# A change to a kernel

A Trainium2 kernel in Tile for eight cores. Each change is traced through the code before it is run; then its result is given, and at the end why.

## The inputs

From the reference program:

~~~python
D_MODEL = 1024
BATCH = 1
SEQ = 1024
DEPTH = 2
DEC_BATCH = 1
DEC_SEQ = 2048
PAST_LEN = 128
N_EVEN = (DEPTH + 1) // 2
N_ODD = DEPTH // 2
EPS = 1e-6
F32 = jnp.float32
S5_WIDTH = D_MODEL // 2
S5_GROUP = 16
S5_GROUPS = S5_WIDTH // S5_GROUP
S5_STATE = 64
DT_MIN = 1e-3
DT_MAX = 1e-1
RW_WIDTH = D_MODEL // 2
RW_HEAD = 64
RW_HEADS = RW_WIDTH // RW_HEAD
RW_LORA_W = 64
RW_LORA_A = 64
RW_LN_EPS = 64e-5
RW_SHIFTED = 3 * RW_WIDTH + RW_LORA_W + RW_LORA_A
EVEN_IN = 2 * S5_WIDTH + RW_SHIFTED + RW_WIDTH
EVEN_MIX = S5_WIDTH + RW_WIDTH
AT_HEADS = 16
AT_KV_HEADS = 4
AT_GROUP = AT_HEADS // AT_KV_HEADS
AT_HEAD_DIM = D_MODEL // AT_HEADS
AT_WINDOW = 128
AT_BLOCK = 128
AT_WIDTH = AT_HEADS * AT_HEAD_DIM
AT_KV_WIDTH = AT_KV_HEADS * AT_HEAD_DIM
ODD_IN = 2 * AT_WIDTH + 2 * AT_KV_WIDTH
NEG_INF = -1e30
kernel_name = "hybrid_s5_rwkv7_swa_encoder"
~~~

The reference program's inputs, by name, type and shape, before any split over the cores:

~~~text
x_prompt: bfloat16 [1, 1024, 1024]
x_sample: bfloat16 [1, 2048, 1024]
ev_norm: bfloat16 [1, 1024]
ev_w_in: bfloat16 [1, 1024, 3200]
s5_a_re: bfloat16 [1, 2, 32, 64]
s5_a_im: bfloat16 [1, 2, 32, 64]
s5_log_dt: bfloat16 [1, 2, 32]
s5_b_re: bfloat16 [1, 2, 32, 64, 16]
s5_b_im: bfloat16 [1, 2, 32, 64, 16]
s5_c_re: bfloat16 [1, 2, 32, 16, 64]
s5_c_im: bfloat16 [1, 2, 32, 16, 64]
s5_d: bfloat16 [1, 512]
s5_glu_w: bfloat16 [1, 512, 512]
s5_glu_b: bfloat16 [1, 512]
rw_mu: bfloat16 [1, 1664]
rw_w0: bfloat16 [1, 2, 512]
rw_w_up: bfloat16 [1, 2, 64, 512]
rw_a0: bfloat16 [1, 512]
rw_a_up: bfloat16 [1, 64, 512]
rw_k_k: bfloat16 [1, 512]
rw_k_a: bfloat16 [1, 512]
rw_r_k: bfloat16 [1, 8, 64]
rw_ln_g: bfloat16 [1, 512]
rw_ln_b: bfloat16 [1, 512]
ev_w_out: bfloat16 [1, 1024, 1024]
od_norm: bfloat16 [1, 1024]
od_w_in: bfloat16 [1, 1024, 2560]
at_q_norm: bfloat16 [1, 64]
at_k_norm: bfloat16 [1, 64]
at_sink: bfloat16 [1, 16]
od_w_out: bfloat16 [1, 1024, 1024]
~~~

## The kernel

This version passes the check below. Parts that the changes do not touch are left out, as marked.

~~~python
import math
import ml_dtypes
import numpy as np
import concourse.bass as bass
import concourse.tile as tile
from concourse import mybir
F16 = mybir.dt.float16
BF = mybir.dt.bfloat16
F32 = mybir.dt.float32
AF = mybir.ActivationFunctionType
OP = mybir.AluOpType
AX = mybir.AxisListType
RG = [list(range(8))]
# ... lines 14 to 37 left out
def _host_consts():
# ... lines 39 to 55 left out
    nm = np.zeros((128, 6, 2, 64), np.float32)
    r = sp
    for l, b in enumerate((1, 2, 4, 8, 16, 32)):
        pair = (r // (2 * b)) == (q // (2 * b))
        lo = pair & ((r // b) % 2 == 1) & ((q // b) % 2 == 0)
# ... lines 61 to 64 left out
    c["eye8"] = np.tile((sp == q).astype(np.float16)[:, None, :], (1, 8, 1))
# ... lines 66 to 70 left out
    pb = np.concatenate([np.arange(32)[::-1], np.arange(64)[::-1]])
# ... lines 72 to 90 left out
    sl = 2.0 ** (-8.0 * np.arange(1, 17) / 16)
    c["isl"] = np.tile((1 / sl)[None], (128, 1)).astype(np.float32)
    return c
SLOPES = [float(np.exp2(np.float32(-8.0 * h / 16))) for h in range(1, 17)]
def kernel(tc, ins, outs):
    nc = tc.nc
    pid = nc.partition_id()
    PE, V, S, G, Y = nc.tensor, nc.vector, nc.scalar, nc.gpsimd, nc.sync
    hc = _host_consts()
# ... lines 100 to 109 stand in the diff
            t = pc.tile(list(a.shape), dt, name="c_" + name)
            idx = tuple(slice(None) for _ in a.shape)
            Y.dma_start(out=t[idx], in_=d[idx])
            return t
        ident = const("ident")
        pa = tc.sbuf_pool(name="pa", bufs=1, side="right")
        esA = ExitStack()
        pa = esA.enter_context(pa)
# ... lines 118 to 239 stand in the diff
        TOEP = p5.tile([128, 4, 4, 512], F16, name="TOEP")
        ROT = p5.tile([128, 4, 4, 96], F32, name="ROT")
        DEC = p5.tile([128, 4, 96], F32, name="DEC")
        sel = const("sel")
        identb = pc.tile([128, 128], BF, name="identb")
        V.tensor_copy(identb[:], ident[:])
        def s5_setup():
            def T(shape, dt=F32, name="s5t"):
                return pa.tile(shape, dt, name=name)
# ... lines 249 to 255 left out
            for d in range(2):
                Y.dma_start(out=ld[d * 64:d * 64 + 64], in_=ins["s5_log_dt"][0, d].partition_broadcast(64))
# ... lines 258 to 260 left out
            for j, n in enumerate(("re", "im")):
                Y.dma_start(out=ar0[:, j], in_=ins["s5_a_" + n][0].rearrange("d g n -> g d n"))
                Y.dma_start(out=cr0[:, j], in_=ins["s5_c_" + n][0].rearrange("d g c n -> (g c) d n"))
                for d in range(2):
# ... lines 265 to 270 stand in the diff
            for j in range(2):
                tp = bank([128, 128], BF)
                PE.transpose(tp[:, 0:4], ar0[:, j].rearrange("g d n -> g (d n)"), identb[0:4, 0:4])
                PE.transpose(tp[:, 64:128], cr0[:, j].rearrange("g d n -> g (d n)"), identb[0:64, 0:64])
                V.tensor_copy(A[:, j], tp[:, 0:4])
                V.tensor_copy(C[:, j].rearrange("p g c -> p (g c)"), tp[:, 64:128])
# ... lines 277 to 353 left out
            def cm(out, pw1, v1, pw2, v2, op, n, eng):
                def pb(t):
                    return t.unsqueeze(2).to_broadcast([128, n, 16])
                def vb(t):
                    return t.unsqueeze(1).to_broadcast([128, n, 16])
                m1 = pa.tile([128, 34, 16], F32, name="m1", tag="m1" + eng, bufs=1)
                m2 = pa.tile([128, 34, 16], F32, name="m2", tag="m2" + eng, bufs=1)
                e = V if eng == "v" else G
                e.tensor_tensor(m1[:, 0:n], pb(pw1), vb(v1), OP.mult)
# ... lines 363 to 369 stand in the diff
                cm(WB[:, 1, g], P2[:, 0, g], BB[:, 1, g], P2[:, 1, g], BB[:, 0, g], OP.add, 32, e)
            for ri in range(2):
                for gh in range(2):
                    tp = bank([128, 2, 4, 128], F16)
                    for g in range(2):
                        for a in range(4):
                            PE.transpose(tp[:, g, a], WB[:, ri, gh * 2 + g, a * 8:a * 8 + 8].rearrange("p s c -> p (s c)"), ident[:])
                    (S.copy if gh else V.tensor_copy)(WST[:, ri, gh * 2:gh * 2 + 2], tp[:])
# ... lines 378 to 380 left out
            for g in range(4):
                kb = []
                for d in range(2):
                    h = slice(d * 64, d * 64 + 64)
                    o = 2 if d else 0
                    b = bank([16, 32, 16])
                    for ri in range(2):
                        PE.matmul(b[:], lhsT=BH[h, ri, g], rhs=CL[h, ri, g, o:o + 32], start=(ri == 0), stop=(ri == 1))
                    kb.append(b)
                V.tensor_tensor(dd[:, g], dd[:, g], kb[0][:, 0], OP.add)
                V.tensor_tensor(KR[:, g, 31], dd[:, g], kb[1][:, 31], OP.add)
                S.copy(KR[:, g, 0:31], kb[1][:, 0:31])
                V.tensor_copy(KR[:, g, 32:63], kb[0][:, 1:32])
            for i in range(8):
# ... lines 395 to 401 stand in the diff
                for k in range(8):
                    PE.matmul(pb[:], lhsT=hT[:, k, i * 128:(i + 1) * 128], rhs=wZ[j][:, k], start=(k == 0), stop=(k == 7))
                th = pw.tile([128, 512], F32, name="zth")
                S.activation(th[:], pb[:], AF.Tanh, scale=0.5)
                V.tensor_scalar(th[:], th[:], 0.5, 0.5, OP.mult, OP.add)
                V.tensor_tensor(zs[:, i, j], pb[:], th[:], OP.mult)
        esA.close()
        pg = es.enter_context(tc.sbuf_pool(name="pg", bufs=1, side="right", reuse_waits="tile"))
        wglu = pg.tile([128, 4, 512], BF, name="wglu")
        Y.dma_start(out=wglu[:], in_=ins["s5_glu_w"][0].rearrange("(c p) n -> p c n", p=128))
        bglu = pg.tile([1, 512], BF, name="bglu")
        Y.dma_start(out=bglu[:], in_=ins["s5_glu_b"][0].unsqueeze(0))
# ... lines 414 to 421 stand in the diff
        EM = pr.tile([128, NCH], F32, name="EM")
        YL = pr.tile([128, 24, 64], F16, name="YL")
        BV = pr.tile([128, 24, 64], F16, name="BV")
        SST = pr.tile([128, NCH, 64], F16, name="SST")
        YB = pr.tile([128, 24, 64], F16, name="YB")
        phalf = pr.tile([128, 8], F32, name="phalf")
# ... lines 428 to 432 left out
        def group(seq, t0):
# ... lines 434 to 436 left out
            xb = [bufs[b][seq] for b in range(3)]
            def win(b, tl, w, n=128):
                o = PADL + (t0 + tl) * 128 + w
                return xb[b][:, o:o + n]
            cp = bank([128, 512])
            for j, w in enumerate((0, -1, 1)):
                PE.matmul(cp[:], lhsT=dg[:, 2, min(j, 1)], rhs=win(2, 0, w, 512), start=(j == 0), stop=(j == 2))
# ... lines 444 to 449 stand in the diff
                pb = bank([128, 4, 2, 64])
                for tl in range(4):
# ... lines 452 to 458 stand in the diff
                for tl in range(2):
                    q = hf * 2 + tl
                    PE.matmul(pb[:, tl], lhsT=twla[:, q * 128:(q + 1) * 128], rhs=wl[:], start=True, stop=False)
                    PE.matmul(pb[:, tl], lhsT=ones[:], rhs=bl[:], start=False, stop=True)
# ... lines 463 to 468 stand in the diff
                PE.matmul(ex[:, :, d], lhsT=cum[:, 2 * d], rhs=sa[:, :, d * 64:(d + 1) * 64], start=True, stop=True)
                PE.matmul(ic[:, :, d], lhsT=cum[:, 2 * d + 1], rhs=sa[:, :, d * 64:(d + 1) * 64], start=True, stop=True)
            md = bank([128, 8])
            for tl in range(4):
                PE.matmul(md[:, 2 * tl:2 * tl + 2], lhsT=sa[:, tl, 0:128], rhs=half[:], start=True, stop=True)
            S.activation(EM[:, c0:c0 + 8], md[:], AF.Exp, scale=-C0)
            EA = pt.tile([128, 4, 2, 64], F32, name="EA", bufs=1)
            ER = pt.tile([128, 4, 2, 64], F32, name="ER", bufs=1)
            EB = pt.tile([128, 4, 2, 64], F32, name="EB", bufs=1)
# ... lines 478 to 483 stand in the diff
            t2 = pt.tile([128, 4, 64], F16, name="t2")
            kr = pt.tile([128, 4, 64], F16, name="kr")
            bb = pt.tile([128, 4, 64], F16, name="bb")
            st = pt.tile([128, 4, 4], F32, name="st")
            V.tensor_tensor(kk[:], k, chv(0), OP.mult)
            G.tensor_tensor(t1[:], kk[:], kk[:], OP.mult)
            V.tensor_reduce(st[:, 0], t1[:], AX.X, OP.add)
            G.tensor_scalar(st[:, 0], st[:, 0], 1e-24, None, OP.max)
            G.tensor_tensor(st[:, 1], st[:, 0], phalf[:, 0:4], OP.pow)
            V.tensor_tensor(kk[:], kk[:], st[:, 1].unsqueeze(2).to_broadcast([128, 4, 64]), OP.mult)
            V.tensor_tensor(t2[:], a, chv(1), OP.mult)
            V.tensor_tensor(t2[:], t2[:], chv(5), OP.add)
            V.tensor_tensor(kr[:], k, t2[:], OP.mult)
            V.tensor_tensor(bb[:], kk[:], a, OP.mult)
            rr = pt.tile([128, 4, 64], F32, name="rr", tag="t1", bufs=1)
            G.tensor_tensor(rr[:], r, chv(4), OP.mult)
# ... lines 500 to 505 stand in the diff
            ka = pt.tile([128, 4, 2, 64], BF, name="ka")
            def bc(q):
                return q.unsqueeze(2).to_broadcast([128, 4, 2, 64])
            for d in range(2):
                V.tensor_tensor(AM[:, :, d, 0], kk[:], EA[:, :, d], OP.mult)
                V.tensor_tensor(be[:, :, d], bb[:], EB[:, :, d], OP.mult)
                V.tensor_tensor(ka[:, :, d], kr[:], EB[:, :, d], OP.mult)
# ... lines 513 to 518 stand in the diff
                for tl in range(2):
                    q = hf * 2 + tl
# ... lines 521 to 526 stand in the diff
                    gb = bank([128, 2, 2, 2, 64])
                    dr = slice(d * 64, d * 64 + 64)
                    for tl in range(2):
                        q = hf * 2 + tl
                        for p in range(2):
                            pp = slice(p * 64, p * 64 + 64)
                            for j in range(2):
                                PE.matmul(gb[pp, tl, j], lhsT=FT[dr, q, j, pp], rhs=FT[dr, q, 2:4, pp], start=True, stop=True)
# ... lines 535 to 540 stand in the diff
            Yt = pt.tile([128, 4, 2, 64], F16, name="Yt", tag="Yt", bufs=3)
            t3 = pt.tile([128, 4, 2, 64], F16, name="t3", tag="Pn")
            for d in range(2):
# ... lines 544 to 549 stand in the diff
                for q, d, p in quad:
# ... lines 551 to 556 stand in the diff
                    for n, (q, d, p) in enumerate(quad):
                        PE.matmul(xp[p, q, d], lhsT=Yt[p, q, d], rhs=Pn[p, q, d], start=False, stop=(n == 15), skip_group_check=True)
                    X2 = pt.tile([128, 4, 2, 64], F16, name="X", tag="X", bufs=3)
                    S.copy(X2[:], xp[:])
                yp = bank([128, 4, 2, 64])
                PE.matmul(yp[:], lhsT=ident[:], rhs=Yt[:], start=True, stop=False, skip_group_check=True)
                for n, (q, d, p) in enumerate(quad):
                    PE.matmul(yp[p, q, d], lhsT=Pn[p, q, d], rhs=Yt[p, q, d], start=False, stop=(n == 15), skip_group_check=True)
# ... lines 565 to 574 stand in the diff
                for q, d, p in quad:
                    if q // 2 == hf:
                        PE.matmul(zp[p, q - 2 * hf, d], lhsT=Yt[p, q, d], rhs=AM[p, q, d], start=True, stop=True)
                if hf:
# ... lines 579 to 584 stand in the diff
                PE.matmul(mq[:, :, 0], lhsT=ident[:], rhs=eye8[:, 0:4], start=True, stop=False, skip_group_check=True)
                PE.matmul(mq[:, :, 1], lhsT=identb[:], rhs=FT[:, :, 3, pp], start=False, stop=False, skip_group_check=True)
                for q in range(4):
                    for d in range(2):
                        dr = slice(d * 64, d * 64 + 64)
# ... lines 590 to 592 left out
                V.tensor_tensor(MQ[:, c0 + p:c0 + 8:2].rearrange("p q a n -> p q (a n)"), mq[:].rearrange("p q a n -> p q (a n)"),
                                emv.unsqueeze(2).to_broadcast([128, 4, 128]), OP.mult)
                ncp = bank([128, 4, 64])
                for q in range(4):
                    for d in range(2):
                        dr = slice(d * 64, d * 64 + 64)
# ... lines 599 to 604 stand in the diff
                    pp = slice(p * 64, p * 64 + 64)
                    for d in range(2):
                        PE.matmul(yl[pp, q], lhsT=GT[pp, d, q, 1, 1], rhs=v[pp, q], start=(d == 0), stop=False)
                        PE.matmul(yl[pp, q], lhsT=GT[pp, d, q, 0, 1], rhs=nWU[pp, q, d, 1], start=False, stop=(d == 1))
            S.copy(YL[:, g0:g0 + 4], yl[:])
        def chain_init(seq):
            lo, n = (0, 16) if seq == 0 else (16, 32)
            G.memset(SST[0:64, lo], 0.0)
            G.memset(SST[64:128, lo + n - 1], 0.0)
        def chain(seq, steps):
            lo, n = (0, 16) if seq == 0 else (16, 32)
# ... lines 616 to 627 stand in the diff
                    c = 2 * (g0 + q) + p
# ... lines 629 to 644 stand in the diff
            V.tensor_tensor(YB[:, g0:g0 + n], y[:], BV[:, g0:g0 + n], OP.add)
        UU = pr.tile([128, 4, 4, 96], F16, name="UU")
        HIN = pr.tile([128, 2, 4, 96], F16, name="HIN")
        YA0 = pr.tile([96, 4, 512], F16, name="YA0")
        YAg = pr.tile([96, 32, 64], F16, name="YAg")
        def s5_main():
            for g in range(4):
                ub = bank([128, 384])
                for sq in range(2):
                    J = (32, 64)[sq]
                    o = ub[:, 0:128] if sq == 0 else ub[:, 128:384]
                    uvw = bufs[1][sq][0:64, PADL:PADL + LEN[sq]].rearrange("p (j a s) -> p a j s", a=4, s=8)
# ... lines 657 to 662 stand in the diff
                for g in range(4):
                    for a in range(4):
                        PE.matmul(b[:, g], lhsT=WST[:, ri, g, 3 - a], rhs=UU[:, g, a], start=(a == 0), stop=(a == 3))
# ... lines 666 to 671 stand in the diff
            G.tensor_tensor(T[1][:], si[:], ROT[:, 1], OP.mult)
            G.tensor_tensor(T[0][:], T[0][:], T[1][:], OP.add)
# ... lines 674 to 679 stand in the diff
            for src, dst in ((T[0], sr), (T[2], si)):
                for h, rev in ((slice(0, 64), 0), (slice(64, 128), 1)):
                    V.tensor_tensor_scan(fl(dst, h, rev), fl(DEC, h, rev), fl(src, h, rev), 0.0, OP.mult, OP.add)
            G.tensor_tensor(T[0][:], sr[:], ROT[:, 2], OP.mult)
# ... lines 684 to 694 stand in the diff
                    PE.matmul(b[:], lhsT=UU[:, g, a], rhs=TOEP[:, g, 3 - a], start=(a == 0), stop=False)
# ... lines 696 to 726 stand in the diff
            inc = 0
            for j in range(2):
                inc += cc.remote_dma_broadcast_einops(ybr[:, 1 + j], YB[:, 8 + j:24:2], remote_sem=cc.sems[1], rearrange="R t S c -> S t R c")
            cc.wait_inc(cc.sems[1], inc, acquire=[ybr[:, 1:3]])
        if DBG:
            DBG.dump("YB", YB[:])
            DBG.dump("YAg", YAg[:])
        esR.close()
        esX.close()
        pd = es.enter_context(tc.sbuf_pool(name="pd", bufs=1, reuse_waits="tile"))
        p2 = es.enter_context(tc.sbuf_pool(name="p2", bufs=2, reuse_waits="tile"))
        wo1 = pd.tile([128, 8, 1024], BF, name="wo1")
        Y.dma_start(out=wo1[:], in_=ins["ev_w_out"][0].rearrange("(c p) n -> p c n", p=128))
# ... lines 740 to 749 left out
        S.dma_start(out=wo2[:], in_=ins["od_w_out"][0].rearrange("(c p) n -> p c n", p=128))
        g2 = pd.tile([128, 1024], BF, name="g2")
        Y.dma_start(out=g2[:], in_=ins["od_norm"][0].partition_broadcast(128))
        qkb = pd.tile([128, 2, 64], BF, name="qkb")
        Y.dma_start(out=qkb[:, 0], in_=ins["at_q_norm"][0].partition_broadcast(128))
        Y.dma_start(out=qkb[:, 1], in_=ins["at_k_norm"][0].partition_broadcast(128))
        skb = pd.tile([128, 16], BF, name="skb")
        Y.dma_start(out=skb[:], in_=ins["at_sink"][0].partition_broadcast(128))
        nd = pd.tile([128, 3, 384], BF, name="nd")
        Y.dma_start(out=nd[:], in_=nc.inline_tensor(hc["nd"], name="hc_nd")[bass.ds(pid, 1)].rearrange("o p i k -> p (o i) k"))
        isl = pd.tile([128, 16], F32, name="isl")
        Y.dma_start(out=isl[:], in_=nc.inline_tensor(hc["isl"], name="hc_isl")[:, :])
        x2 = pd.tile([128, 3, 1024], BF, name="x2")
        Y.dma_start(out=x2[:, 0], in_=ins["x_prompt"][0])
        Y.dma_start(out=x2[:, 1:3], in_=ins["x_sample"][0].rearrange("(j p) d -> p j d", p=128))
# ... lines 765 to 771 left out
        for i in range(3):
            yaf = yar[:, i].rearrange("p r c -> p (r c)")
            tp = bank([128, 4, 128], F16)
# ... lines 775 to 778 left out
            gb = bank([128, 512])
# ... lines 780 to 790 left out
        for i in range(3):
            V.tensor_tensor(mix[:, i, 1], ybr[:, i].rearrange("p r c -> p (r c)"), zs[:, i, 1], OP.mult)
            tp = bank([128, 8, 128], F16)
# ... lines 794 to 799 left out
            for j in range(2):
                ob = bank([128, 512])
# ... lines 802 to 808 left out
        kvall = nc.dram_tensor("kvall", [8, 128, 1536], F16)
# ... lines 810 to 835 left out
        with tc.collective(replica_groups=RG, shared_outs=[kvall[:, :, :]], sems=1) as cc:
            inc = cc.remote_dma_broadcast_einops(kvall[:, :, :].rearrange("r p n -> p r n"), kv[:].rearrange("p i a n -> p (i a n)"), remote_sem=cc.sems[0], repeat="R p f -> S p R f")
            cc.wait_inc(cc.sems[0], inc, acquire=[kvall[:, :, :]])
        for i in range(3):
            for j in range(2):
# ... lines 841 to 845 left out
                tp = bank([128, 4, 128], F16)
# ... lines 847 to 861 left out
        for n, blk in enumerate(blocks):
# ... lines 863 to 865 left out
            tp = bank([128, 4, 128], F16)
            for h in range(4):
                PE.transpose(tp[:, h], kd[:, h].rearrange("p u n -> p (u n)"), ident[:])
            V.tensor_copy(kT[:, :, n], tp[:])
        yo = pd.tile([128, 3, 1024], BF, name="yo")
        yall = [pd.tile([128, 8, 1024], BF, name="yall%d" % i, tag=("wo1", "w2q", "w2z")[i]) for i in range(3)]
        for i in range(3):
            b0 = (0, 3, 4)[i]
# ... lines 874 to 896 stand in the diff
            V.tensor_tensor(den[:], den[:], es_[:], OP.add)
            V.reciprocal(den[:], den[:])
            og = p2.tile([128, 1024], F16, name="og")
            for j in range(2):
                of = p2.tile([128, 8, 64], F32, name="of")
                V.tensor_tensor(of[:], ob[j][:], den[:, j * 8:j * 8 + 8].unsqueeze(2).to_broadcast([128, 8, 64]), OP.mult)
                G.tensor_tensor(og[:, j * 512:(j + 1) * 512], of[:].rearrange("p h n -> p (h n)"), sz[:, i, j * 512:(j + 1) * 512], OP.mult)
            tp = bank([128, 8, 128], F16)
# ... lines 905 to 914 left out
        with tc.collective(replica_groups=RG, shared_outs=[t[:] for t in yall], sems=3) as cc:
            for i in range(3):
                inc = cc.remote_dma_broadcast_einops(yall[i][:], yo[:, i], remote_sem=cc.sems[i], repeat="R p f -> S p R f")
                cc.wait_inc(cc.sems[i], inc, acquire=[yall[i][:]])
                if i == 0:
                    dst = outs[0][0].rearrange("(r p) d -> p r d", p=128)
                else:
                    dst = outs[1][0].rearrange("(r j p) d -> j p r d", p=128, j=2)[i - 1]
                for q in range(2):
                    (S if q else Y).dma_start(out=dst[:, q * 4:q * 4 + 4], in_=yall[i][:, q * 4:q * 4 + 4])
~~~

## The check

Each version is built for the chip and then run in the instruction-level simulator with its race detector on. The run must end, and the outputs must be finite and agree with the reference within bounds. A version can fail by a data race, a semaphore race, a deadlock, NaN or inf, wrong values, a read of memory that it has not written, or a refusal by the build. The simulator fills memory that was never written with NaN and refuses most reads of bytes that still belong to an earlier tile. Tile gives a tile its slot at its first write; tiles of one tag take their slots in the order in which the code first writes them, while other ready work may be reordered; a deadlock over slots is found when the kernel is built.

## Change 1, to the kernel above

~~~diff
--- before.py
+++ after.py
@@ -100,10 +100,19 @@
     from contextlib import ExitStack
     es = ExitStack()
     with es:
-        ps = es.enter_context(tc.psum_pool(name="ps", bufs=8))
+        ps = es.enter_context(tc.psum_pool(name="ps", bufs=6))
+        pcb = es.enter_context(tc.psum_pool(name="pcb", bufs=2))
         pc = es.enter_context(tc.sbuf_pool(name="pc", bufs=1))
         def bank(shape, dt=F32):
             return ps.tile(shape, dt, name="bk")
+        def run(streams):
+            live = [[off, g] for off, g in streams]
+            while live:
+                for e in list(live):
+                    if e[0] > 0:
+                        e[0] -= 1
+                    elif next(e[1], "end") == "end":
+                        live.remove(e)
         def const(name, dt=F16):
             a = hc[name]
             d = nc.inline_tensor(a, name="hc_" + name)
@@ -118,122 +127,11 @@
         x = pa.tile([128, 3, 1024], BF, name="x")
         Y.dma_start(out=x[:, 0], in_=ins["x_prompt"][0])
         Y.dma_start(out=x[:, 1:3], in_=ins["x_sample"][0].rearrange("(j p) d -> p j d", p=128))
+        pw = es.enter_context(tc.sbuf_pool(name="pw", bufs=2))
+        esX = ExitStack()
+        px = esX.enter_context(tc.sbuf_pool(name="px", bufs=1))
         gB = pa.tile([128, 1024], BF, name="gB")
         S.dma_start(out=gB[:], in_=ins["ev_norm"][0].partition_broadcast(128))
-        W = ins["ev_w_in"][0].rearrange("(c p) n -> p c n", p=128)
-        wC = pa.tile([128, 8, 128], BF, name="wC")
-        S.dma_start(out=wC[:], in_=W[:, :, 2560:2688])
-        wA = pa.tile([128, 8, 8, 2, 64], BF, name="wA")
-        wB = pa.tile([128, 8, 8, 2, 64], BF, name="wB")
-        for n, (dst, hf, off) in enumerate(((wA, 0, 1024), (wA, 1, 1536), (wB, 0, 0), (wB, 1, 2048))):
-            raw = pa.tile([128, 8, 512], BF, name="raw", tag="raw", bufs=2)
-            (S if n % 2 else Y).dma_start(out=raw[:], in_=W[:, :, off:off + 512])
-            V.tensor_copy(dst[:, :, :, hf, :], raw[:].rearrange("p c (h n) -> p c h n", h=8))
-        wZ = []
-        for n, off in enumerate((512, 2688)):
-            raw = pa.tile([128, 8, 512], BF, name="raw", tag="raw", bufs=2)
-            (S if n % 2 else Y).dma_start(out=raw[:], in_=W[:, :, off:off + 512])
-            wZ.append(raw)
-        cum = const("cum")
-        half = const("half")
-        gmask = const("gmask")
-        nmask = const("nmask")
-        eye8 = const("eye8")
-        mu = pc.tile([128, 3], BF, name="mu")
-        for col, (off, dyn) in enumerate([(0, 64), (None, 0), (1536, 0)]):
-            pass
-        mrow = ins["rw_mu"][0]
-        V.memset(mu[:], 0.0)
-        Y.dma_start(out=mu[0:64, 0:1], in_=mrow[bass.ds(pid * 64, 64)].unsqueeze(1))
-        Y.dma_start(out=mu[64:128, 0:1], in_=mrow[bass.ds(pid * 64 + 512, 64)].unsqueeze(1))
-        Y.dma_start(out=mu[64:128, 1:2], in_=mrow[bass.ds(pid * 64 + 1024, 64)].unsqueeze(1))
-        Y.dma_start(out=mu[:, 2:3], in_=mrow[1536:1664].unsqueeze(1))
-        muf = pc.tile([128, 2, 3], F32, name="muf")
-        V.tensor_scalar(muf[:, 0], mu[:], -1.0, 1.0, OP.mult, OP.add)
-        V.tensor_scalar(muf[:, 1], mu[:], 0.5, 0.0, OP.mult, OP.add)
-        dg = pc.tile([128, 3, 2, 128], F16, name="dg")
-        for b in range(3):
-            for j in range(2):
-                V.tensor_scalar(dg[:, b, j], ident[:], muf[:, j, b:b + 1], None, OP.mult)
-        wl = pc.tile([128, 192], F16, name="wl")
-        V.memset(wl[:], 0.0)
-        wlb = pc.tile([128, 192], BF, name="wlb")
-        V.memset(wlb[:], 0.0)
-        for d in range(2):
-            Y.dma_start(out=wlb[0:64, d * 64:(d + 1) * 64], in_=ins["rw_w_up"][0, d])
-        Y.dma_start(out=wlb[64:128, 128:192], in_=ins["rw_a_up"][0])
-        V.tensor_copy(wl[:], wlb[:])
-        bl = pc.tile([1, 192], BF, name="bl")
-        for d in range(2):
-            Y.dma_start(out=bl[0:1, d * 64:(d + 1) * 64], in_=ins["rw_w0"][0, d].unsqueeze(0))
-        Y.dma_start(out=bl[0:1, 128:192], in_=ins["rw_a0"][0].unsqueeze(0))
-        ones = pc.tile([1, 128], F16, name="ones")
-        V.memset(ones[:], 1.0)
-        chb = pc.tile([128, 5, 64], BF, name="chb")
-        for j, n in enumerate(["rw_k_k", "rw_k_a", "rw_ln_g", "rw_ln_b"]):
-            Y.dma_start(out=chb[:, j], in_=ins[n][0].partition_broadcast(128))
-        Y.dma_start(out=chb[:, 4], in_=ins["rw_r_k"][0, 0].partition_broadcast(128))
-        chp = pc.tile([128, 6, 64], F16, name="chp")
-        V.tensor_copy(chp[:, 0:5], chb[:])
-        V.tensor_scalar(chp[:, 5], chb[:, 1], -1.0, 1.0, OP.mult, OP.add)
-        def chv(j, n=4):
-            return chp[:, j:j + 1, :].to_broadcast([128, n, 64])
-        zs = pc.tile([128, 3, 2, 512], F16, name="zs")
-        ss = pa.tile([128, 3], F32, name="ss")
-        rs = pa.tile([128, 3], F32, name="rs")
-        epsr = pc.tile([128, 3], F32, name="epsr")
-        G.memset(epsr[:], -0.5)
-        sqj = pa.tile([128, 1024], F16, name="sqj")
-        hT = pa.tile([128, 8, 384], F16, name="hT")
-        srcA = pa.tile([128, 8, 384], F16, name="srcA")
-        srcB = pa.tile([128, 8, 384], F16, name="srcB")
-        srcC = pa.tile([128, 384], F16, name="srcC")
-        pw = es.enter_context(tc.sbuf_pool(name="pw", bufs=2))
-        def rms(xin, gb, hTt, pool, sqj, ss, rs, tiles=(0, 1, 2)):
-            for i in tiles:
-                S.activation(sqj[:], xin[:, i], AF.Square, accum_out=ss[:, i:i + 1])
-                G.tensor_scalar(ss[:, i:i + 1], ss[:, i:i + 1], 1.0 / 1024, 1e-6, OP.mult, OP.add)
-                G.tensor_tensor(rs[:, i:i + 1], ss[:, i:i + 1], epsr[:, i:i + 1], OP.pow)
-                xn = pool.tile([128, 1024], F16, name="xn")
-                V.scalar_tensor_tensor(xn[:], xin[:, i], rs[:, i:i + 1], gb[:], OP.mult, OP.mult)
-                tp = bank([128, 8, 128], F16)
-                for k in range(8):
-                    PE.transpose(tp[:, k], xn[:, k * 128:(k + 1) * 128], ident[:])
-                S.copy(hTt[:, 0:4, i * 128:(i + 1) * 128], tp[:, 0:4])
-                V.tensor_copy(hTt[:, 4:8, i * 128:(i + 1) * 128], tp[:, 4:8])
-        rms(x, gB, hT, pw, sqj, ss, rs)
-        def proj(dst, lhs, eng):
-            pb = bank([128, 384])
-            for k in range(8):
-                PE.matmul(pb[:], lhsT=lhs(k), rhs=hT[:, k], start=(k == 0), stop=(k == 7))
-            (S.copy if eng else V.tensor_copy)(dst, pb[:])
-        proj(srcC[:], lambda k: wC[:, k], 0)
-        def two(w, k, h):
-            return w[:, k, h].rearrange("p a n -> p (a n)")
-        for h in range(8):
-            proj(srcA[:, h], lambda k: two(wA, k, h), h % 2)
-        for h in range(8):
-            proj(srcB[:, h], lambda k: two(wB, k, h), h % 2)
-        esX = ExitStack()
-        px = esX.enter_context(tc.sbuf_pool(name="px", bufs=1))
-        LEN = [1024, 2048]
-        PADL = 16
-        bufs = [[px.tile([128, PADL + n + PADL], F16, name="xb%s%d" % (b, i)) for i, n in enumerate(LEN)] for b in "ABC"]
-        for b in range(3):
-            for i, n in enumerate(LEN):
-                G.memset(bufs[b][i][:, 0:PADL], 0.0)
-                G.memset(bufs[b][i][:, PADL + n:], 0.0)
-        def inner(b, i):
-            return bufs[b][i][:, PADL:PADL + LEN[i]]
-        sl = [slice(0, 128), slice(128, 384)]
-        with tc.collective(replica_groups=RG, shared_outs=[inner(b, i) for b in range(3) for i in range(2)], sems=2) as cc:
-            for i in range(2):
-                n = [128, 256][i]
-                inc = 0
-                inc += cc.remote_dma_broadcast_einops(inner(2, i).rearrange("p (r f) -> p r f", r=8), srcC[:, sl[i]], remote_sem=cc.sems[i], repeat="R p f -> S p R f")
-                for b, sr in ((0, srcA), (1, srcB)):
-                    inc += cc.remote_dma_broadcast_einops(inner(b, i).rearrange("p (r f) -> p r f", r=8), sr[:, :, sl[i]], remote_sem=cc.sems[i], rearrange="R p S f -> S p R f")
-                cc.wait_inc(cc.sems[i], inc, acquire=[inner(b, i) for b in range(3)])
         p5 = esX.enter_context(tc.sbuf_pool(name="p5", bufs=1))
         CL = p5.tile([128, 2, 4, 34, 16], F16, name="CL")
         WST = p5.tile([128, 2, 4, 4, 128], F16, name="WST")
@@ -265,6 +163,7 @@
                     Y.dma_start(out=br0[d * 64:d * 64 + 64, j], in_=ins["s5_b_" + n][0, d].rearrange("g n c -> n g c"))
             db = T([16, 4, 16], BF, name="db")
             Y.dma_start(out=db[:], in_=ins["s5_d"][0].rearrange("(g c) -> g c", c=16).partition_broadcast(16))
+            yield
             A = T([128, 2, 4], name="A5")
             C = T([128, 2, 4, 16], name="C5")
             B = T([128, 2, 4, 16], name="B5")
@@ -363,7 +262,7 @@
                 e.tensor_tensor(m2[:, 0:n], pb(pw2), vb(v2), OP.mult)
                 e.tensor_tensor(out, m1[:, 0:n], m2[:, 0:n], op)
             for g in range(4):
-                e = "vvgv"[g]
+                e = "vgvg"[g]
                 cm(CL[:, 0, g], PR[:, 0, g], C[:, 0, g], PR[:, 1, g], C[:, 1, g], OP.subtract, 34, e)
                 cm(CL[:, 1, g], PR[:, 2, g], C[:, 0, g], PR[:, 0, g], C[:, 1, g], OP.subtract, 34, e)
                 cm(WB[:, 0, g], P2[:, 0, g], BB[:, 0, g], P2[:, 1, g], BB[:, 1, g], OP.subtract, 32, e)
@@ -395,7 +294,121 @@
                 for a in range(4):
                     o = 8 * a + i
                     (Y if a % 2 else S).dma_start(out=TOEP[i * 16:i * 16 + 16, :, a], in_=KR[:, :, o:o + 32].rearrange("p g t c -> p g (t c)"))
-        s5_setup()
+        s5s = s5_setup()
+        next(s5s)
+        W = ins["ev_w_in"][0].rearrange("(c p) n -> p c n", p=128)
+        wC = pa.tile([128, 8, 128], BF, name="wC")
+        S.dma_start(out=wC[:], in_=W[:, :, 2560:2688])
+        wA = pa.tile([128, 8, 8, 2, 64], BF, name="wA")
+        wB = pa.tile([128, 8, 8, 2, 64], BF, name="wB")
+        for n, (dst, hf, off) in enumerate(((wA, 0, 1024), (wA, 1, 1536), (wB, 0, 0), (wB, 1, 2048))):
+            raw = pa.tile([128, 8, 512], BF, name="raw", tag="raw", bufs=2)
+            (S if n % 2 else Y).dma_start(out=raw[:], in_=W[:, :, off:off + 512])
+            V.tensor_copy(dst[:, :, :, hf, :], raw[:].rearrange("p c (h n) -> p c h n", h=8))
+        wZ = []
+        for n, off in enumerate((512, 2688)):
+            raw = pa.tile([128, 8, 512], BF, name="raw", tag="raw", bufs=2)
+            (S if n % 2 else Y).dma_start(out=raw[:], in_=W[:, :, off:off + 512])
+            wZ.append(raw)
+        cum = const("cum")
+        half = const("half")
+        gmask = const("gmask")
+        nmask = const("nmask")
+        eye8 = const("eye8")
+        mu = pc.tile([128, 3], BF, name="mu")
+        for col, (off, dyn) in enumerate([(0, 64), (None, 0), (1536, 0)]):
+            pass
+        mrow = ins["rw_mu"][0]
+        V.memset(mu[:], 0.0)
+        Y.dma_start(out=mu[0:64, 0:1], in_=mrow[bass.ds(pid * 64, 64)].unsqueeze(1))
+        Y.dma_start(out=mu[64:128, 0:1], in_=mrow[bass.ds(pid * 64 + 512, 64)].unsqueeze(1))
+        Y.dma_start(out=mu[64:128, 1:2], in_=mrow[bass.ds(pid * 64 + 1024, 64)].unsqueeze(1))
+        Y.dma_start(out=mu[:, 2:3], in_=mrow[1536:1664].unsqueeze(1))
+        muf = pc.tile([128, 2, 3], F32, name="muf")
+        V.tensor_scalar(muf[:, 0], mu[:], -1.0, 1.0, OP.mult, OP.add)
+        V.tensor_scalar(muf[:, 1], mu[:], 0.5, 0.0, OP.mult, OP.add)
+        dg = pc.tile([128, 3, 2, 128], F16, name="dg")
+        for b in range(3):
+            for j in range(2):
+                V.tensor_scalar(dg[:, b, j], ident[:], muf[:, j, b:b + 1], None, OP.mult)
+        wl = pc.tile([128, 192], F16, name="wl")
+        V.memset(wl[:], 0.0)
+        wlb = pc.tile([128, 192], BF, name="wlb")
+        V.memset(wlb[:], 0.0)
+        for d in range(2):
+            Y.dma_start(out=wlb[0:64, d * 64:(d + 1) * 64], in_=ins["rw_w_up"][0, d])
+        Y.dma_start(out=wlb[64:128, 128:192], in_=ins["rw_a_up"][0])
+        V.tensor_copy(wl[:], wlb[:])
+        bl = pc.tile([1, 192], BF, name="bl")
+        for d in range(2):
+            Y.dma_start(out=bl[0:1, d * 64:(d + 1) * 64], in_=ins["rw_w0"][0, d].unsqueeze(0))
+        Y.dma_start(out=bl[0:1, 128:192], in_=ins["rw_a0"][0].unsqueeze(0))
+        ones = pc.tile([1, 128], F16, name="ones")
+        V.memset(ones[:], 1.0)
+        chb = pc.tile([128, 5, 64], BF, name="chb")
+        for j, n in enumerate(["rw_k_k", "rw_k_a", "rw_ln_g", "rw_ln_b"]):
+            Y.dma_start(out=chb[:, j], in_=ins[n][0].partition_broadcast(128))
+        Y.dma_start(out=chb[:, 4], in_=ins["rw_r_k"][0, 0].partition_broadcast(128))
+        chp = pc.tile([128, 6, 64], F16, name="chp")
+        V.tensor_copy(chp[:, 0:5], chb[:])
+        V.tensor_scalar(chp[:, 5], chb[:, 1], -1.0, 1.0, OP.mult, OP.add)
+        def chv(j, n=4):
+            return chp[:, j:j + 1, :].to_broadcast([128, n, 64])
+        zs = pc.tile([128, 3, 2, 512], F16, name="zs")
+        ss = pa.tile([128, 3], F32, name="ss")
+        rs = pa.tile([128, 3], F32, name="rs")
+        epsr = pc.tile([128, 3], F32, name="epsr")
+        G.memset(epsr[:], -0.5)
+        sqj = pa.tile([128, 1024], F16, name="sqj")
+        hT = pa.tile([128, 8, 384], F16, name="hT")
+        srcA = pa.tile([128, 8, 384], F16, name="srcA")
+        srcB = pa.tile([128, 8, 384], F16, name="srcB")
+        srcC = pa.tile([128, 384], F16, name="srcC")
+        def rms(xin, gb, hTt, pool, sqj, ss, rs, tiles=(0, 1, 2)):
+            for i in tiles:
+                S.activation(sqj[:], xin[:, i], AF.Square, accum_out=ss[:, i:i + 1])
+                G.tensor_scalar(ss[:, i:i + 1], ss[:, i:i + 1], 1.0 / 1024, 1e-6, OP.mult, OP.add)
+                G.tensor_tensor(rs[:, i:i + 1], ss[:, i:i + 1], epsr[:, i:i + 1], OP.pow)
+                xn = pool.tile([128, 1024], F16, name="xn")
+                V.scalar_tensor_tensor(xn[:], xin[:, i], rs[:, i:i + 1], gb[:], OP.mult, OP.mult)
+                tp = bank([128, 8, 128], F16)
+                for k in range(8):
+                    PE.transpose(tp[:, k], xn[:, k * 128:(k + 1) * 128], ident[:])
+                S.copy(hTt[:, 0:4, i * 128:(i + 1) * 128], tp[:, 0:4])
+                V.tensor_copy(hTt[:, 4:8, i * 128:(i + 1) * 128], tp[:, 4:8])
+        rms(x, gB, hT, pw, sqj, ss, rs)
+        def proj(dst, lhs, eng):
+            pb = bank([128, 384])
+            for k in range(8):
+                PE.matmul(pb[:], lhsT=lhs(k), rhs=hT[:, k], start=(k == 0), stop=(k == 7))
+            (S.copy if eng else V.tensor_copy)(dst, pb[:])
+        proj(srcC[:], lambda k: wC[:, k], 0)
+        def two(w, k, h):
+            return w[:, k, h].rearrange("p a n -> p (a n)")
+        for h in range(8):
+            proj(srcA[:, h], lambda k: two(wA, k, h), h % 2)
+        for h in range(8):
+            proj(srcB[:, h], lambda k: two(wB, k, h), h % 2)
+        for _ in s5s:
+            pass
+        LEN = [1024, 2048]
+        PADL = 16
+        bufs = [[px.tile([128, PADL + n + PADL], F16, name="xb%s%d" % (b, i)) for i, n in enumerate(LEN)] for b in "ABC"]
+        for b in range(3):
+            for i, n in enumerate(LEN):
+                G.memset(bufs[b][i][:, 0:PADL], 0.0)
+                G.memset(bufs[b][i][:, PADL + n:], 0.0)
+        def inner(b, i):
+            return bufs[b][i][:, PADL:PADL + LEN[i]]
+        sl = [slice(0, 128), slice(128, 384)]
+        with tc.collective(replica_groups=RG, shared_outs=[inner(b, i) for b in range(3) for i in range(2)], sems=2) as cc:
+            for i in range(2):
+                n = [128, 256][i]
+                inc = 0
+                inc += cc.remote_dma_broadcast_einops(inner(2, i).rearrange("p (r f) -> p r f", r=8), srcC[:, sl[i]], remote_sem=cc.sems[i], repeat="R p f -> S p R f")
+                for b, sr in ((0, srcA), (1, srcB)):
+                    inc += cc.remote_dma_broadcast_einops(inner(b, i).rearrange("p (r f) -> p r f", r=8), sr[:, :, sl[i]], remote_sem=cc.sems[i], rearrange="R p S f -> S p R f")
+                cc.wait_inc(cc.sems[i], inc, acquire=[inner(b, i) for b in range(3)])
         for i in range(3):
             for j in range(2):
                 pb = bank([128, 512])
@@ -414,8 +427,8 @@
         yar = pg.tile([128, 3, 8, 64], F16, name="yar")
         ybr = pg.tile([128, 3, 8, 64], F16, name="ybr")
         esR = ExitStack()
-        pr = esR.enter_context(tc.sbuf_pool(name="pr", bufs=1))
-        pt = esR.enter_context(tc.sbuf_pool(name="pt", bufs=2))
+        pr = esR.enter_context(tc.sbuf_pool(name="pr", bufs=1, reuse_waits="tile"))
+        pt = esR.enter_context(tc.sbuf_pool(name="pt", bufs=2, reuse_waits="tile"))
         NCH = 48
         MQ = pr.tile([128, NCH, 2, 64], BF, name="MQ")
         NCt = pr.tile([128, NCH, 64], F16, name="NCt")
@@ -444,6 +457,7 @@
             twla = pt.tile([128, 512], F16, name="twla", bufs=1)
             S.activation(twla[0:64], cp[0:64], AF.Tanh)
             S.copy(twla[64:128], cp[64:128])
+            yield
             rk = pt.tile([128, 4, 2, 64], F16, name="rk")
             uv = pt.tile([128, 4, 2, 64], F16, name="uv")
             for b, dst in ((0, rk), (1, uv)):
@@ -452,7 +466,8 @@
                     for j, w in enumerate((0, -1, 1)):
                         PE.matmul(pb[:, tl], lhsT=win(b, tl, w), rhs=dg[:, b, min(j, 1)], start=(j == 0), stop=(j == 2))
                 (V.tensor_copy if b else S.copy)(dst[:], pb[:])
-                r, k, v = rk[:, :, 0], rk[:, :, 1], uv[:, :, 1]
+                yield
+            r, k, v = rk[:, :, 0], rk[:, :, 1], uv[:, :, 1]
             sa = pt.tile([128, 4, 192], F16, name="sa")
             for hf in range(2):
                 pb = bank([128, 2, 192])
@@ -463,6 +478,7 @@
                 th = pt.tile([128, 2, 192], F32, name="lth", bufs=1)
                 S.activation(th[:], pb[:], AF.Tanh, scale=0.5)
                 V.tensor_scalar(sa[:, hf * 2:hf * 2 + 2], th[:], 0.5, 0.5, OP.mult, OP.add)
+            yield
             ex = bank([128, 4, 2, 64])
             ic = bank([128, 4, 2, 64])
             for d in range(2):
@@ -478,6 +494,7 @@
             S.activation(EA[:], ex[:], AF.Exp, scale=-C0)
             S.activation(ER[:], ic[:], AF.Exp, scale=-C0)
             S.activation(EB[:], ic[:], AF.Exp, scale=C0)
+            yield
             a = sa[:, :, 128:192]
             kk = pt.tile([128, 4, 64], F16, name="kk")
             t1 = pt.tile([128, 4, 64], F32, name="t1", bufs=1)
@@ -500,6 +517,7 @@
             G.tensor_tensor(rr[:], rr[:], kr[:], OP.mult)
             V.tensor_reduce(st[:, 2], rr[:], AX.X, OP.add)
             V.tensor_tensor(BV[:, g0:g0 + 4], v, st[:, 2].unsqueeze(2).to_broadcast([128, 4, 64]), OP.mult)
+            yield
             AM = pt.tile([128, 4, 2, 2, 64], BF, name="AM")
             ro = pt.tile([128, 4, 2, 64], BF, name="ro")
             be = pt.tile([128, 4, 2, 64], BF, name="be")
@@ -513,6 +531,7 @@
                 G.tensor_tensor(ro[:, :, d], r, ER[:, :, d], OP.mult)
             al = pt.tile([128, 4, 2, 64], BF, name="al")
             G.tensor_copy(al[:], AM[:, :, :, 0])
+            yield
             FT = pt.tile([128, 4, 4, 128], BF, name="FT")
             for hf in range(2):
                 tp = bank([128, 2, 4, 128], BF)
@@ -521,6 +540,7 @@
                     for j, sr in enumerate((be, ka, al, ro)):
                         PE.transpose(tp[:, tl, j], sr[:, q].rearrange("p d n -> p (d n)"), identb[:])
                 (V.tensor_copy if hf else S.copy)(FT[:, hf * 2:hf * 2 + 2], tp[:])
+            yield
             GT = pt.tile([128, 2, 4, 2, 2, 64], BF, name="GT")
             for hf in range(2):
                 for d in range(2):
@@ -535,6 +555,7 @@
                     V.tensor_tensor(GT[:, d, hf * 2:hf * 2 + 2].rearrange("p a b c n -> p (a b) (c n)"),
                                     gb[:].rearrange("p a b c n -> p (a b) (c n)"),
                                     gmask[:, d].rearrange("p c n -> p (c n)").unsqueeze(1).to_broadcast([128, 4, 128]), OP.mult)
+            yield
             def nmb(l):
                 return nmask[:, l].unsqueeze(1).to_broadcast([128, 4, 2, 64])
             X = pt.tile([128, 4, 2, 64], F16, name="X", tag="X", bufs=3)
@@ -544,6 +565,7 @@
                 G.tensor_tensor(t3[:, :, d], GT[:, d, :, 0, 0], nmask[:, 0, d:d + 1].to_broadcast([128, 4, 64]), OP.mult)
             G.tensor_tensor(Yt[:].rearrange("p a b n -> p (a b) n"), t3[:].rearrange("p a b n -> p (a b) n"), eye8[:], OP.add)
             V.transpose(X[:].rearrange("p a b n -> p (a b n)"), Yt[:].rearrange("p a b n -> p (a b n)"))
+            yield
             quad = [(q, d, slice(p * 64, p * 64 + 64)) for q in range(4) for d in range(2) for p in range(2)]
             for l in range(1, 6):
                 pp = bank([128, 4, 2, 64])
@@ -551,6 +573,7 @@
                     PE.matmul(pp[p, q, d], lhsT=GT[p, d, q, 0, 0], rhs=X[p, q, d], start=True, stop=True)
                 Pn = pt.tile([128, 4, 2, 64], F16, name="Pn")
                 V.tensor_tensor(Pn[:], pp[:], nmb(l), OP.mult)
+                yield
                 if l < 5:
                     xp = bank([128, 4, 2, 64])
                     PE.matmul(xp[:], lhsT=ident[:], rhs=X[:], start=True, stop=False, skip_group_check=True)
@@ -565,10 +588,12 @@
                 Y2 = pt.tile([128, 4, 2, 64], F16, name="Yt", tag="Yt", bufs=3)
                 S.copy(Y2[:], yp[:])
                 X, Yt = X2, Y2
+                yield
             mv = bank([128, 4, 2, 64])
             for q, d, p in quad:
                 PE.matmul(mv[p, q, d], lhsT=GT[p, d, q, 1, 0], rhs=v[p, q], start=True, stop=True)
             V.tensor_copy(AM[:, :, :, 1], mv[:])
+            yield
             nWU = pt.tile([128, 4, 2, 2, 64], BF, name="nWU")
             for hf in range(2):
                 zp = bank([128, 2, 2, 2, 64])
@@ -579,6 +604,7 @@
                     V.tensor_scalar(nWU[:, 2:4], zp[:], -1.0, None, OP.mult)
                 else:
                     S.mul(nWU[:, 0:2], zp[:], -1.0)
+            yield
             for p in range(2):
                 pp = slice(p * 64, p * 64 + 64)
                 mq = bank([128, 4, 2, 64])
@@ -599,6 +625,7 @@
                         PE.matmul(ncp[dr, q], lhsT=ka[pp, q, d], rhs=v[pp, q], start=True, stop=False)
                         PE.matmul(ncp[dr, q], lhsT=be[pp, q, d], rhs=nWU[pp, q, d, 1], start=False, stop=True)
                 V.tensor_tensor(NCt[:, c0 + p:c0 + 8:2], ncp[:], emv.unsqueeze(2).to_broadcast([128, 4, 64]), OP.mult)
+                yield
             yl = bank([128, 4, 64])
             for q in range(4):
                 for p in range(2):
@@ -616,12 +643,17 @@
             for i in steps:
                 if i >= n - 1:
                     continue
-                cb = bank([128, 2, 64])
+                while (seq, i // 8) not in done or (seq, (n - 1 - i) // 8) not in done:
+                    yield
+                cb = pcb.tile([128, 2, 64], F32, name="cb")
                 for d, (c, nx) in enumerate(((lo + i, lo + i + 1), (lo + n - 1 - i, lo + n - 2 - i))):
                     dr = slice(d * 64, d * 64 + 64)
                     PE.matmul(cb[dr, d], lhsT=MQ[dr, c, 0], rhs=SST[dr, c], start=True, stop=True)
                     V.scalar_tensor_tensor(SST[dr, nx], cb[dr, d], EM[dr, c:c + 1], NCt[dr, c], OP.mult, OP.add)
+                if i % 2:
+                    yield
         def final(g0, n=8):
+            yield
             yp = bank([128, n, 64])
             for q in range(n):
                 for p in range(2):
@@ -629,16 +661,19 @@
                     PE.matmul(yp[p * 64:p * 64 + 64, q], lhsT=MQ[:, c, 1], rhs=SST[:, c], start=True, stop=True)
             y = pt.tile([128, n, 64], F32, name="yf", bufs=1)
             sq = pt.tile([128, n, 64], F32, name="ysq", bufs=1)
+            yield
             s1 = pt.tile([128, n], F32, name="s1")
             s2 = pt.tile([128, n], F32, name="s2")
             V.tensor_tensor(y[:], yp[:], YL[:, g0:g0 + n], OP.add)
             V.tensor_reduce(s1[:], y[:], AX.X, OP.add)
             V.tensor_scalar(s1[:], s1[:], 1.0 / 64, None, OP.mult)
             V.tensor_tensor(y[:], y[:], s1[:].unsqueeze(2).to_broadcast([128, n, 64]), OP.subtract)
+            yield
             S.activation(sq[:], y[:], AF.Square)
             V.tensor_reduce(s2[:], sq[:], AX.X, OP.add)
             G.tensor_scalar(s2[:], s2[:], 1.0 / 64, 64e-5, OP.mult, OP.add)
             G.tensor_tensor(s2[:], s2[:], phalf[:, 0:n], OP.pow)
+            yield
             V.tensor_tensor(y[:], y[:], s2[:].unsqueeze(2).to_broadcast([128, n, 64]), OP.mult)
             G.tensor_tensor(y[:], y[:], chv(2, n), OP.mult)
             G.tensor_tensor(y[:], y[:], chv(3, n), OP.add)
@@ -657,6 +692,7 @@
                     for i in range(8):
                         PE.matmul(o.rearrange("p (a j) -> p a j", a=4), lhsT=sel[:, g, 112 - 16 * i:240 - 16 * i], rhs=uvw[:, :, :, 7 - i], start=(i == 0), stop=(i == 7))
                     S.copy(UU[:, g, :, sq * 32:sq * 32 + J], o.rearrange("p (a j) -> p a j", a=4))
+                yield
             st = []
             for ri in range(2):
                 b = bank([128, 4, 96])
@@ -666,6 +702,7 @@
                 t = pt.tile([128, 4, 96], F32, name="s5s%d" % ri, bufs=1)
                 S.copy(t[:], b[:])
                 st.append(t)
+                yield
             sr, si = st
             T = [pw.tile([128, 4, 96], F32, name="s5w%d" % i, tag=("zth", "xn")[i % 2]) for i in range(4)]
             G.tensor_tensor(T[0][:], sr[:], ROT[:, 0], OP.mult)
@@ -674,6 +711,7 @@
             G.tensor_tensor(T[2][:], si[:], ROT[:, 0], OP.mult)
             G.tensor_tensor(T[3][:], sr[:], ROT[:, 1], OP.mult)
             G.tensor_tensor(T[2][:], T[2][:], T[3][:], OP.subtract)
+            yield
             def fl(t, h, rev):
                 f = t[h].rearrange("p g j -> p (g j)")
                 return f[:, ::-1] if rev else f
@@ -684,11 +722,13 @@
             G.tensor_tensor(T[1][:], si[:], ROT[:, 3], OP.mult)
             G.tensor_tensor(T[2][:], si[:], ROT[:, 2], OP.mult)
             G.tensor_tensor(T[3][:], sr[:], ROT[:, 3], OP.mult)
+            yield
             G.memset(HIN[0:64, :, :, 0], 0.0)
             G.memset(HIN[64:128, :, :, 95], 0.0)
             for h, o, i in ((slice(0, 64), slice(1, 96), slice(0, 95)), (slice(64, 128), slice(0, 95), slice(1, 96))):
                 V.tensor_tensor(HIN[h, 0, :, o], T[0][h, :, i], T[1][h, :, i], OP.subtract)
                 V.tensor_tensor(HIN[h, 1, :, o], T[2][h, :, i], T[3][h, :, i], OP.add)
+            yield
             for g in range(4):
                 b = bank([96, 512])
                 for a in range(4):
@@ -696,31 +736,29 @@
                 for ri in range(2):
                     PE.matmul(b[:], lhsT=HIN[:, ri, g], rhs=CL[:, ri, g, 1:33], start=False, stop=(ri == 1))
                 (S.copy if g % 2 else V.tensor_copy)(YA0[:, g], b[:])
+                yield
             S.activation(YAg[:].rearrange("p t (g c) -> p g t c", g=4), YA0[:].rearrange("p g (t c) -> p g t c", c=16), AF.Gelu_apprx_tanh)
-        s5_main()
-        def a2a_in(t, lo, n):
-            return t
-        YAd = nc.dram_tensor("ya_scr", [3072, 64], F16)
-        Y.dma_start(out=YAd[:, :].rearrange("(j t) c -> j (t c)", t=32), in_=YAg[:].rearrange("p t c -> p (t c)"))
-        with tc.collective(replica_groups=RG, shared_outs=[yar[:]], sems=1) as cc:
-            inc = cc.remote_dma_broadcast_einops(yar[:, 0], YAd[0:1024].rearrange("(s t) c -> t s c", t=128), remote_sem=cc.sems[0], rearrange="R t S c -> S t R c")
-            for j in range(2):
-                inc += cc.remote_dma_broadcast_einops(yar[:, 1 + j], YAd[1024:3072].rearrange("(s j t) c -> j t s c", j=2, t=128)[j], remote_sem=cc.sems[0], rearrange="R t S c -> S t R c")
-            cc.wait_inc(cc.sems[0], inc, acquire=[yar[:]])
-        group(0, 0)
-        group(0, 4)
+        def s5_send():
+            yield from s5_main()
+            YAd = nc.dram_tensor("ya_scr", [3072, 64], F16)
+            Y.dma_start(out=YAd[:, :].rearrange("(j t) c -> j (t c)", t=32), in_=YAg[:].rearrange("p t c -> p (t c)"))
+            with tc.collective(replica_groups=RG, shared_outs=[yar[:]], sems=1) as cc:
+                inc = cc.remote_dma_broadcast_einops(yar[:, 0], YAd[0:1024].rearrange("(s t) c -> t s c", t=128), remote_sem=cc.sems[0], rearrange="R t S c -> S t R c")
+                for j in range(2):
+                    inc += cc.remote_dma_broadcast_einops(yar[:, 1 + j], YAd[1024:3072].rearrange("(s j t) c -> j t s c", j=2, t=128)[j], remote_sem=cc.sems[0], rearrange="R t S c -> S t R c")
+                cc.wait_inc(cc.sems[0], inc, acquire=[yar[:]])
         chain_init(0)
-        chain(0, range(16))
-        group(1, 0)
-        group(1, 12)
         chain_init(1)
-        chain(1, range(0, 8))
-        final(0)
-        group(1, 4)
-        group(1, 8)
-        chain(1, range(8, 32))
-        final(8)
-        final(16)
+        done = set()
+        def lane(gs):
+            for g in gs:
+                yield from group(*g)
+                done.add((g[0], g[1] // 4))
+        def post(seq, first, n):
+            yield from chain(seq, range(first, n))
+            for q in range(n // 16):
+                yield from final((0 if seq == 0 else 8) + 8 * q)
+        run([(0, lane([(1, 0), (1, 4), (0, 0)])), (8, lane([(1, 12), (1, 8), (0, 4)])), (12, s5_send()), (0, post(1, 0, 32)), (0, post(0, 0, 16))])
         with tc.collective(replica_groups=RG, shared_outs=[ybr[:]], sems=2) as cc:
             inc = cc.remote_dma_broadcast_einops(ybr[:, 0], YB[:, 0:8], remote_sem=cc.sems[0], rearrange="R t S c -> S t R c")
             cc.wait_inc(cc.sems[0], inc, acquire=[ybr[:, 0]])
@@ -874,23 +912,28 @@
             mx = p2.tile([128, 16], F32, name="mx")
             nm = p2.tile([128, 16], F32, name="nm")
             den = p2.tile([128, 16], F32, name="den")
-            ob = [bank([128, 8, 64]) for _ in range(2)]
-            for h in range(16):
+            ob = [pcb.tile([128, 8, 64], F32, name="cb") for _ in range(2)]
+            def head(h, i=i, b0=b0, mx=mx, nm=nm, den=den, ob=ob):
                 hp = slice((h % 2) * 64, (h % 2) * 64 + 64)
                 sb = bank([128, 384])
                 PE.matmul(sb[:], lhsT=qT[hp, i, h // 2], rhs=kT[hp, h // 4, b0:b0 + 3], start=True, stop=True)
                 sc = p2.tile([128, 384], F32, name="sc", bufs=3)
                 V.tensor_tensor_reduce(sc[:], sb[:], nd[:, i], SLOPES[h], sink[:, h:h + 1], OP.add, OP.max, accum_out=mx[:, h:h + 1])
                 G.tensor_scalar(nm[:, h:h + 1], mx[:, h:h + 1], -1.0, None, OP.mult)
+                yield
                 pr_ = p2.tile([128, 384], F16, name="prb", bufs=3)
                 S.activation(pr_[:], sc[:], AF.Exp, bias=nm[:, h:h + 1], accum_out=den[:, h:h + 1])
+                yield
                 tp = bank([128, 3, 128], F16)
                 for k in range(3):
                     PE.transpose(tp[:, k], pr_[:, k * 128:(k + 1) * 128], ident[:])
                 pT = p2.tile([128, 3, 128], F16, name="pT", bufs=3)
                 (S.copy if h % 4 == 3 else V.tensor_copy)(pT[:], tp[:])
+                yield
                 for k in range(3):
                     PE.matmul(ob[h // 8][:, h % 8], lhsT=pT[:, k], rhs=blocks[b0 + k][:, 1, (h // 4) * 64:(h // 4) * 64 + 64], start=(k == 0), stop=(k == 2))
+                yield
+            run([(h, head(h)) for h in range(16)])
             es_ = p2.tile([128, 16], F32, name="es_")
             V.tensor_tensor(es_[:], sink[:], mx[:], OP.subtract)
             S.activation(es_[:], es_[:], AF.Exp)
~~~

### Trace

1. Hunks in order.
- Hunk 1: `ps` shrinks from 8 to 6 banks, `pcb` adds 2, and a driver `run` appears.
- Hunk 2: `pw`, `px` and `p5` open early, and the projection block is cut.
- Hunk 3: `s5_setup` gains one `yield`.
- Hunk 4: the engine string becomes `"vgvg"`.
- Hunk 5: the setup is split by `next(s5s)`, with projections between, then the drain and the collective.
- Hunk 6: `pr` and `pt` get `reuse_waits="tile"`.
- Next hunks: yields in `group`, `chain`, `final` and `s5_main`. `cb` moves to `pcb`.
- Next: the schedule becomes `run([...])` over two lanes, `s5_send` and two `post` streams.
- Last: attention heads become generators, with `ob` on `pcb` tag `cb`.

2. PSUM size. Banks total 6 + 2 = 8, and the Trainium skill gives 8 of 2 KiB. `ob` is [128, 8, 64] F32, 2048 bytes, so one bank. The chain's [128, 2, 64] takes one slot of the same tag.

3. Pool stack. On the left side the order was pc, pw, px, p5, and it still is. `esX` closes px and p5, both above pw, after `esR` closes pr and pt. Tiles taken from `px` after `p5` is open resemble pw's `s5w` tiles, taken after px, p5, pr and pt were opened in the passing code. No tile shape or bufs count grew.

4. Names in the early half of `s5_setup`. Before its `yield` the printed lines only issue `Y.dma_start` into `ar0`, `cr0`, `br0`, `ld` and `db`. They need `pa`, `ins` and `T`, all present. Lines 249 to 255 and 258 to 260 are left out. The second half needs `ident`, `identb`, `bank`, `CL` and `WST`. The first three exist before it, and it now runs later than `epsr`, `chv` and the rest. `for _ in s5s: pass` finishes it, so TOEP and WST have writers before `s5_main`.

5. `"vgvg"`. `cm` picks `m1g`/`m2g` for groups 1 and 3. Both tags already existed for group 2. The printed operands `PR`, `C`, `P2` and `BB` must be SBUF for GpSimd. All four were read by GpSimd at g = 2 already, so only the index differs. Two-input GpSimd work is slower but legal.

6. `run` semantics. `next(e[1], "end")` returns None at a yield, so the stream stays. Offset 8 means first service in round 8. Does a `post` stream spin for ever? Its loop yields while `(seq, i // 8)` is missing from `done`. The lanes add (1,0), (1,1), (0,0) and (1,3), (1,2), (0,1). Seq 1 at i=0 needs 0 and 31//8=3; at i=8 it needs 1 and 23//8=2. At i=30 it needs 3 and 0. Seq 0 at i=0 needs 0 and 15//8=1. All arrive, so tracing ends.

7. Yield count per group: after twla 1, rk/uv 2, sa 1, exponentials 1, BV 1, al 1, FT 1, GT 1, X 1, which is 10. The l loop gives 10 more, mv 1, nWU 1, and the p loop 2, so 24. Lane A starts groups at rounds 0, 24, 48 and ends at 72; lane B starts at 8, 32, 56 and ends at 80. The lanes are always 8 or 16 segments apart.

8. Single-slot tags: can lane B's first write precede lane A's last read in code order? `twla` lives in segments 0 to 3. `EA`, `ER`, `EB` live in 4 to 6. `lth` and `t1`/`rr` live inside one segment. A gap of at least 8 keeps every such window disjoint, so no slot waits on a reader that stands later in the code.

9. Two-slot tags such as `rk`, `sa`, `AM`, `GT`, `nWU`: each lane owns one at most, because the next group begins after `S.copy(YL...)`. Two lanes need two. `Pn` with `t3`: `t3` dies in its own segment and each `Pn` dies in the segment after it, giving one per lane. `X` and `Yt`, three slots: the old `X` is last read by `xp` before `X2` is written, and the old `Yt` by `yp` before `Y2`. At l = 5 `X2` stays the old tile and is no longer read after `pp`. The count is at most two.

10. `final` holds `yp` across a yield, the only `bk` tile to do so. Chain 1 starts at round 32, stops before i=8, resumes at 56, and with a yield per odd i ends near 67. `final(8)` then runs over four yields, `final(16)` after it. Between writing `yp` and `V.tensor_tensor(y[:], yp[:], ...)` each lane traces one segment, whose tiles are read at once. Live banks: `yp` plus at most three, against six. `yf` is one slot: seq 0's final comes after round 80, when seq 1's finals are over, and within one stream they are serial.

11. Could a bank wait for the chain and the chain for a bank? `yp` at the head of tag `bk` waits for SST. The chain draws from `cb`, and its inputs `MQ`, `NCt`, `EM` come from groups traced earlier. No dependence runs forward. With one or two `cb` live, `pcb` suffices.

12. Data order in `chain`. `done.add` follows the whole group, so `MQ`, `NCt`, `EM`, `YL` and `BV` have writers before their readers. `chain_init` writes SST columns 0 and 15, 16 and 47 for the two directions. Steps i=0..14 and 0..30 fill the others. `final` takes g0 = 0, 8, 16, covering the 24 tiles of YB.

13. `s5_main` under yields. `T` uses `zth` and `xn`, two tiles each with two slots, and no printed lane line allocates from `pw`. Its `b` banks are copied before each yield. `s5_send` has no yield inside the collective, and every core traces the same order, so peers meet the same collective in the same sequence.

14. `reuse_waits="tile"` on pr and pt: do they overwrite pa bytes still read, such as `hT` or `srcA`? pg already lies over pa with that setting, and pd and p2 over pr. The name says a wait per tile, and a remote send's source read is an access of its tile. How the builder implements it is not printed.

15. Attention. Head h runs segments in rounds h..h+3. `sc`, `prb` and `pT` live over one yield, one at a time in code order against three slots. `sb` and `tp` are consumed before the yield. PV groups for one `ob` bank: the three matmuls k=0..2 of a head stand together, so `first_mm` of the next head comes after `stop`. The Trainium skill says a new first matmul clears the bank's bits without changing data, so finished columns stay. Default arguments bind `i`, `b0`, `mx` and `ob`. The next i needs `cb` slots freed by the `of` reads, which are traced before it.

16. Weighing. No count exceeds its slots, and every moved read has its writer in front. The riskiest access is `pr`/`pt` over released `pa` memory, closed by the per-tile waits that pg, pd and p2 rely on; the next is `yp` across a yield, closed by its read one segment later with six banks. The residual doubt is in unseen lines. The forecast is a pass.

Verdict before the run: it passes the check (chance of passing: 84 in 100).

### Result

The version passed the check.

## Why change 1 passed

A near version read memory that it had not written, or went out of bounds:

~~~text
concourse.bass_interp.WorkerFailure: Worker process crashed during simulation: 1 (exit code 1), 2 (exit code 1), 3 (exit code 1), 4 (exit code 1), 5 (exit code 1), 6 (exit code 1), 7 (exit code 1), 8 (exit code 1)
Worker 1 raised RuntimeError: Attempt to read data for sbuf tensor MQ_870 (id: 129) accessed memory that's potentially conflicting with
- x_115 (line 127, id: 7)
(The other workers' errors are in this exception's `raised`, and on stderr.)
~~~

From that version to this one:

~~~diff
--- before.py
+++ after.py
@@ -644,4 +644,6 @@
                 if i >= n - 1:
                     continue
+                while (seq, i // 8) not in done or (seq, (n - 1 - i) // 8) not in done:
+                    yield
                 cb = pcb.tile([128, 2, 64], F32, name="cb")
                 for d, (c, nx) in enumerate(((lo + i, lo + i + 1), (lo + n - 1 - i, lo + n - 2 - i))):
@@ -748,13 +750,14 @@
         chain_init(0)
         chain_init(1)
+        done = set()
         def lane(gs):
             for g in gs:
                 yield from group(*g)
+                done.add((g[0], g[1] // 4))
         def post(seq, first, n):
             yield from chain(seq, range(first, n))
             for q in range(n // 16):
                 yield from final((0 if seq == 0 else 8) + 8 * q)
-        run([(0, lane([(1, 0), (1, 4), (0, 0)])), (8, lane([(1, 12), (1, 8), (0, 4)])), (12, s5_send()), (50, post(1, 0, 32))])
-        run([(0, post(0, 0, 16))])
+        run([(0, lane([(1, 0), (1, 4), (0, 0)])), (8, lane([(1, 12), (1, 8), (0, 4)])), (12, s5_send()), (0, post(1, 0, 32)), (0, post(0, 0, 16))])
         with tc.collective(replica_groups=RG, shared_outs=[ybr[:]], sems=2) as cc:
             inc = cc.remote_dma_broadcast_einops(ybr[:, 0], YB[:, 0:8], remote_sem=cc.sems[0], rearrange="R t S c -> S t R c")
~~~

The easiest place to break is the chain's read of `MQ`. Code order is now decided by `run`, and Tile orders a read only behind writes traced before it. The line that keeps it right is `while (seq, i // 8) not in done or (seq, (n - 1 - i) // 8) not in done: yield`, fed by `done.add` after each whole group.

The near version had no such wait and started `post(1, 0, 32)` at offset 50. A group has 24 yields. Lane B starts at round 8, so `group(1, 8)` begins in round 32 and its `p = 1` part is traced in round 55. The chain does two steps a round, so i=8 falls in round 54. For d=1 it reads chunk 16 + 31 - 8 = 39, an odd chunk that `p = 1` writes (`c0` is left out; the chunk numbering follows from `c = 2 * (g0 + q) + p`). The read of `MQ` precedes its write, on bytes that once held `x` in the released `pa`. This matches the message's "MQ_870" against "x_115"; the message names no chunk, so that part is likely.

In the passing version i=8 waits for round 56. The rule comes from the code and from the message.

On a chip. No chip run of this version is shown, and a pass in the simulator leaves that open.

The trace in hindsight. The forecast was right. Step 12 decided it with "`done.add` follows the whole group", supported by step 6 (the waits end) and step 7, whose 24 yields and rounds 24, 48, 72 and 32, 56, 80 recount correctly, as do rounds 32, 56 and 67 in step 10.

Step 16 is false in ranking: "The riskiest access is `pr`/`pt` over released `pa` memory". The near version had the same pools and failed because chain step i=8 was traced in round 54, before the round 55 write; the `while` line closes that.

Step 14 left the builder's handling of `reuse_waits="tile"` open, and step 4 rested partly on left-out lines; the pass settles both for the checker only.

To carry over. When generators are interleaved by round offsets, compute the round in which each consumer's first read of a chunk is traced and the round of its write, or find the readiness test that holds the consumer back.
